# A change to a kernel

A Trainium2 kernel in raw Bass. Each change is traced through the code before it is run; then its result is given, and at the end why.

## The inputs

From the reference program:

~~~python
D_MODEL = 1024
BATCH = 1
SEQ = 128
DEPTH = 1
DEC_BATCH = 1
DEC_SEQ = 128
PAST_LEN = 128
GRID_W = 64
D_S5 = 768
S5_H = 16
N_S5_GROUPS = D_S5 // S5_H
S5_STATE = 64
D_FNET = D_MODEL - D_S5
N_FNET_GROUPS = 4
FNET_GW = D_FNET // N_FNET_GROUPS
N_EXPERTS = 32
TOP_K = 4
D_FF = D_MODEL
SWIGLU_LIMIT = 7.0
SWIGLU_ALPHA = 1.702
RMS_EPS = 1e-6
DT_MIN = 1e-3
DT_MAX = 1e-1
POS_TEMP = 10000.0
kernel_name = 'hymba_s5_fnet_moe_diffusion_step'
_drawn_inputs = setup_inputs
def setup_inputs(seed: int = 0) -> dict:
    key = jax.random.key(seed)
    ks = jax.random.split(key, 32)
    f32 = jnp.float32
    def nrm(k, shape, scale):
        return scale * jax.random.normal(k, shape, f32)
    G, P, H, E, D = N_S5_GROUPS, S5_STATE, S5_H, N_EXPERTS, D_MODEL
    lam_im = jnp.broadcast_to(jnp.pi * jnp.arange(P, dtype=f32), (DEPTH, 2, G, P)) + nrm(ks[7], (DEPTH, 2, G, P), 0.01)
    return {
        'x_prompt': nrm(ks[0], (BATCH, SEQ, D), 1.0),
        'x_sample': nrm(ks[1], (DEC_BATCH, DEC_SEQ, D), 1.0),
        'c': nrm(ks[2], (DEC_BATCH, D), 1.0),
        'state_s5_re': nrm(ks[3], (DEC_BATCH, DEPTH, 2, G, P), 0.3),
        'state_s5_im': nrm(ks[4], (DEC_BATCH, DEPTH, 2, G, P), 0.3),
        'c_ctx': nrm(ks[5], (D,), 1.0),
        'w_ada': nrm(ks[6], (DEPTH, D, 6 * D), D ** -0.5),
        'b_ada': nrm(ks[8], (DEPTH, 6 * D), 0.01),
        'norm1_g': 1.0 + nrm(ks[9], (DEPTH, D), 0.02),
        'w_in': nrm(ks[10], (DEPTH, D, D), D ** -0.5),
        's5_lam_re': -0.5 + nrm(ks[11], (DEPTH, 2, G, P), 0.01),
        's5_lam_im': lam_im,
        's5_log_dt': jax.random.uniform(ks[12], (DEPTH, 2, G), f32, math.log(DT_MIN), math.log(DT_MAX)),
        's5_b_re': nrm(ks[13], (DEPTH, 2, G, P, H), (2 * H) ** -0.5),
        's5_b_im': nrm(ks[14], (DEPTH, 2, G, P, H), (2 * H) ** -0.5),
        's5_c_re': nrm(ks[15], (DEPTH, 2, G, H, P), (2 * P) ** -0.5),
        's5_c_im': nrm(ks[16], (DEPTH, 2, G, H, P), (2 * P) ** -0.5),
        's5_d': nrm(ks[17], (DEPTH, D_S5), 1.0),
        's5_w_glu': nrm(ks[18], (DEPTH, D_S5, D_S5), D_S5 ** -0.5),
        'w_fnet': nrm(ks[19], (DEPTH, N_FNET_GROUPS, FNET_GW, FNET_GW), FNET_GW ** -0.5),
        'w_out': nrm(ks[20], (DEPTH, D, D), D ** -0.5),
        'norm2_g': 1.0 + nrm(ks[21], (DEPTH, D), 0.02),
        'w_router': nrm(ks[22], (DEPTH, D, E), D ** -0.5),
        'b_router': nrm(ks[23], (DEPTH, E), 0.01),
        'w_gate': nrm(ks[24], (DEPTH, E, D, D_FF), D ** -0.5),
        'b_gate': nrm(ks[25], (DEPTH, E, D_FF), 0.01),
        'w_up': nrm(ks[26], (DEPTH, E, D, D_FF), D ** -0.5),
        'b_up': nrm(ks[27], (DEPTH, E, D_FF), 0.01),
        'w_down': nrm(ks[28], (DEPTH, E, D_FF, D), D_FF ** -0.5),
        'b_down': nrm(ks[29], (DEPTH, E, D), 0.01),
        'norm_f_g': 1.0 + nrm(ks[30], (D,), 0.02),
    }
def setup_inputs(seed=0):
    import zlib
    import numpy as np
    out = dict(_drawn_inputs(seed))
    spreads = {}
    factors = {'s5_lam_re': 3.835,
     'b_router': 3.139,
     'b_gate': 8.0,
     'b_up': 8.0,
     'b_down': 8.0,
     'norm_f_g': 2.764}
    for name, (base, spread) in spreads.items():
        noise = np.random.default_rng([zlib.crc32(name.encode()), seed]).standard_normal(out[name].shape)
        drawn = base * np.exp(spread * noise) if base else spread * noise
        out[name] = __import__('jax').numpy.asarray(drawn.astype(out[name].dtype))
    for name, factor in factors.items():
        out[name] = (out[name] * factor).astype(out[name].dtype)
    return out
~~~

## The kernel

This version passes the check below. Parts that the changes do not touch are left out, as marked.

~~~python
import math
from contextlib import ExitStack
import numpy as np
import concourse.bass as bass
from concourse import mybir
F32 = mybir.dt.float32
BF16 = mybir.dt.bfloat16
I32 = mybir.dt.int32
ALU = mybir.AluOpType
ACT = mybir.ActivationFunctionType
AX = mybir.AxisListType
P = 128
D = 1024
L = 128
KD = D // P
CH = 4
NC = L // CH
G = 48
NP = G // 2
HS = 16
ST = 64
DS5 = G * HS
NCT = DS5 // P
TC = 2 * NC
# ... lines 25 to 28 left out
HALF = 512
QU = D // 4
MODW = 256
# ... lines 32 to 37 left out
NSLOT = 12
SCRATCH = 1024
_C = {}
# ... lines 41 to 46 left out
def constant_tile(w_fnet):
# ... lines 48 to 52 left out
    ssel = np.zeros((P, P))
# ... lines 54 to 92 left out
def laid_out(x):
# ... lines 94 to 111 left out
    down = x['w_down'].reshape(1, NE, 4, P, 2, D).transpose(0, 1, 3, 2, 4, 5).reshape(1, NE, D, D)
    return [("constants", constant_tile(x['w_fnet'])), ("positions", position_table()),
            ("tokens", token_rows(x['x_prompt'][0], x['x_sample'][0])), ("params", params), ("b", bt), ("c", ct),
            ("rows", rows), ("skip", skip.reshape(2, HS, NP * HS)), ("w_ada", w_ada), ("w_in5", by_partition(x['w_in'][0][:, :DS5], KD)),
            ("w_inf", by_partition(x['w_in'][0][:, DS5:], KD)),
            ("w_glu", by_partition(w_glu, NCT)), ("w_out", by_partition(w_out, KD)),
            ("biases", np.tile(biases, (3, 1))), ("w_router", by_partition(x['w_router'][0], KD)),
            ("b_router", x['b_router']), ("w_gate", x['w_gate']), ("w_up", x['w_up']), ("w_down", down),
            ("norm_f_g", np.tile(x['norm_f_g'], (P, 1)))]
def build(nc, cst_d, pos_d, x_d, params_d, b_d, c_d, rows_d, skip_d, w_ada, w_in5, w_inf, w_glu, w_out, biases, w_router,
          b_router, w_gate, w_up, w_down, norm_f_g, y_prompt, y_sample, new_re, new_im):
    ctx = ExitStack()
    with ctx:
        BASE = 128 + SCRATCH
        SLOT = 4 * D * 4
        RING = BASE
        A_OFF = RING + 3 * SLOT
        B_OFF = A_OFF + 25344
        C_OFF = B_OFF + 24576
        W_OFF = C_OFF + 24576
        D_OFF = W_OFF + 18432
        U_OFF = D_OFF + 30720
        X_OFF = RING + 11 * SLOT
        HT_OFF = X_OFF + 8192
        F_OFF = RING + NSLOT * SLOT
        def at(name, off, shape, dt=F32):
            n = int(np.prod(shape[1:])) * (2 if dt == BF16 else 4)
            assert off + n <= 229344, name
            return nc.alloc_sbuf_tensor_at(name, shape, dt, offset=off)
        ring = [at(f"ring{i}", RING + i * SLOT, [P, 4, D]) for i in range(NSLOT)]
# ... lines 142 to 147 stand in the diff
        pos = at("pos", B_OFF + 12288, [P, 2, D])
        h_tok = at("h_tok", B_OFF + 12288, [P, 2, D])
        uc = at("uc", B_OFF + 12288, [64, G, CH, HS])
        KK = at("KK", B_OFF, [P, 5, NP, HS])
        ufT = at("ufT", B_OFF + 7680, [P, 2, 2, L])
        Zs = at("Zs", B_OFF + 9728, [P, 2, 2, 256])
        braw = at("braw", B_OFF, [96, 3, D])
# ... lines 155 to 159 left out
        w5 = at("w5", RING, [P, KD, DS5])
        wfn = at("wfn", RING + KD * DS5 * 4, [P, KD, D - DS5])
        rb = at("rb", RING, [P, 3, D])
        h_mid = at("h_mid", RING + 12288, [P, D])
        bb = at("bb", W_OFF, [P, 2, G, 3, HS])
        wglu = at("wglu", W_OFF, [P, NCT, DS5])
        ca = at("ca", D_OFF, [P, 2, 5, G, HS])
        wout = at("wout", RING + SLOT, [P, KD, D])
        U = at("U", U_OFF, [P, NP, TC])
        scan_p = at("scan_p", U_OFF + 6144, [P, 2, 2 * G])
        x_tok = at("x_tok", X_OFF, [P, 2, D])
        sc = at("sc", HT_OFF, [P, 16, G])
        Ap = at("Ap", HT_OFF + 3072, [P, 2, 5, G])
        P4 = at("P4", HT_OFF + 4992, [P, 2, CH, G])
        hT = at("hT", HT_OFF, [P, KD, 256])
        ycT = at("ycT", HT_OFF, [P, KD, 256])
        PT = at("PT", F_OFF, [P, 256])
        Fj = at("Fj", F_OFF + 1024, [P, 2, CH, G])
# ... lines 178 to 184 stand in the diff
        CO = F_OFF + 8192 + 6144
        cst = at("cst", CO, [P, CW])
        CB = CO + _C["triu"][0] * 4
        otmp = at("otmp", CO + _C["ccbd"][0] * 4, [P, HALF])
        selT = at("selT", CB, [P, 2 * P])
        Xs = at("Xs", CB + 1024, [P, QU])
# ... lines 191 to 194 left out
        MD = CO + CW * 4
        mod = at("mod", MD, [P, 6 * MODW])
# ... lines 197 to 202 left out
        modT2 = at("modT2", CB + 1536, [P, 2, KD, 2])
# ... lines 204 to 206 left out
        wrs = at("wrs", MD, [P, KD, 2, NE])
        GA = MD + 6 * MODW * 4
        fso = at("fso", GA + 1856, [G, 2, P])
        gains = at("gains", GA, [P, 2, MODW])
# ... lines 211 to 227 left out
        wrt = at("wrt", GA + 3584 + 224, [P, KD, NE])
# ... lines 229 to 232 left out
        gfs = at("gfs", RING + HOME[0][0][0] * SLOT, [P, D])
        yo = at("yo", RING + SLOT, [P, 2, D])
        sq_end = at("sq_end", RING + SLOT + 8192, [P, 4, HALF])
        def C(name, rows=slice(None)):
            a, b = _C[name]
            return cst[rows, a:b]
        ps = ctx.enter_context(nc.psum_tensor("ps", [P, 8, HALF], F32))
        mods_dram = nc.dram_tensor("mod_rows_kept", [2, 3, D], F32, kind="Internal").ap()
        S = {}
        def sem(name):
            if name not in S:
                S[name] = ctx.enter_context(nc.semaphore(name))
# ... lines 245 to 252 stand in the diff
        for n_, k_ in STAGES:
            first[n_] = len(bank_of)
            for i_ in range(k_ if isinstance(k_, int) else len(k_)):
                b_ = len(bank_of) % NB if isinstance(k_, int) else k_[i_]
                bank_of.append(b_)
                turn_of.append(uses[b_])
                uses[b_] += 1
        bank_full = sem("bank_full")
        bank_drained = [sem(f"bank_drained{b}") for b in range(8)]
        def bank(stage, i=0):
            return ps[:, bank_of[first[stage] + i], :]
        def claim(pe, stage, i=0):
            n = first[stage] + i
            if turn_of[n]:
                pe.wait_ge(bank_drained[bank_of[n]], turn_of[n])
            return bank(stage, i)
        def filled(eng, stage, i=0):
            eng.wait_ge(bank_full, first[stage] + i + 1)
            return bank(stage, i)
        def drained(ins, stage, i=0):
            ins.then_inc(bank_drained[bank_of[first[stage] + i]], 1)
        def emptied(eng, stage, i=0):
            n = first[stage] + i
            eng.wait_ge(bank_drained[bank_of[n]], turn_of[n] + 1)
        OUT = [[ps[:, dq, tau * QU:(tau + 1) * QU] for dq in range(4)] for tau in range(2)]
        def out_half(h):
# ... lines 279 to 296 stand in the diff
        def mod_bank(j):
            b, col = ((5, 0), (7, 0), (6, 0), (6, 1), (7, 0), (5, 0))[j]
            return ps[:, b, col * MODW:(col + 1) * MODW]
        block = ctx.enter_context(nc.Block())
        def tok_rows(j, s):
            b = (j % 2) * 64 + s * 32
            return slice(b, b + 32), j // 2
# ... lines 304 to 316 left out
        def tile_of(turn, m, k):
            a, b = HOME[turn][m]
            return (ring[a] if k < 4 else ring[b])[:, k % 4] if apart(turn, m) else pairs[a][:, k]
        def whole(w):
            return w.rearrange("(p k) c -> p (k c)", k=KD)
# ... lines 322 to 330 left out
        def _(sp):
            def load(dst, src, s):
                sp.dma_start(dst, src).then_inc(sem(s), 16)
            def early(unit):
                h, turn = early_home[unit], early_turn[unit]
                if turn:
                    sp.wait_ge(early_used[h], turn)
                sp.dma_start(early_tile(unit)[:, :, :].rearrange("p k c -> p (k c)"), w_ada[unit[0], unit[1]])\
                    .then_inc(early_in[h], 16)
            load(PT[:, :], params_d, "params_in")
            load(cst[:, :], cst_d, "cst_in")
            load(x_tok[:, :, :].rearrange("p t d -> p (t d)"), x_d, "x_in")
            sp.wait_ge(sem("cleared"), 1)
            for j in range(2):
                load(pos[64 * j + 32:64 * j + 64, :, :].rearrange("p t d -> p (t d)"), pos_d[j], "pos_in")
            early((1, 0))
            early((1, 1))
            load(Bt[:, :, :, :].rearrange("p r g h -> p (r g h)"), b_d, "b_in")
            sp.wait_ge(sem("cleared"), 4)
# ... lines 350 to 360 stand in the diff
                load(skip[r0:r0 + 16, :, :].rearrange("p k h -> p (k h)"), skip_d[g2], "skip_in")
            load(wrt[:, :, :].rearrange("p k e -> p (k e)"), w_router, "route_in")
            sp.wait_ge(early_used[SPARE], 1)
# ... lines 364 to 370 stand in the diff
            for unit in ((4, 1), (5, 0), (5, 1)):
                early(unit)
            sp.wait_ge(sem("KK_ready"), 4)
            for jj in range(CH):
                lags(sp, 1, jj, 0, jj, 1, 5 - jj, "T_in")
# ... lines 376 to 379 left out
            load(wglu[:, :, :].rearrange("p k c -> p (k c)"), w_glu, "wglu_in")
            sp.wait_ge(bank_full, first["yf"] + 1)
            load(brt[:, :], b_router, "route_in")
            sp.wait_ge(sem("T_in"), 16 * N_T)
            sp.wait_ge(sem("T_half_in"), 16 * N_T)
            load(braw[:, :, :].rearrange("p n d -> p (n d)"), biases, "braw_in")
            for i in (1, 2):
                sp.wait_ge(early_used[i], seen[i])
            load(wout[:, :, :].rearrange("p k c -> p (k c)"), w_out, "wout_in")
# ... lines 389 to 393 left out
            def load_half(w, turn, b):
                sp.dma_start(ring[HOME[turn][2][b]][:, :, :].rearrange("p k c -> p (k c)"), half(w, b))\
# ... lines 396 to 401 left out
            sp.wait_ge(early_used[0], seen[0])
# ... lines 403 to 406 left out
            sp.wait_ge(bank_full, first["y"] + 3)
            prefetch(0, 0)
            sp.wait_ge(sem("bias_ready"), 1)
            sp.wait_ge(bank_full, first["zT"] + 3)
# ... lines 411 to 414 left out
            sp.wait_ge(bank_full, first["o3"] + 1)
# ... lines 416 to 419 left out
            sp.wait_ge(bank_full, first["lg1"] + 1)
# ... lines 421 to 456 left out
            for k in range(4):
                sp.dma_start(ring[HOME[1][2][1]][:, k, :],
# ... lines 459 to 464 left out
        def loc_out(copy, b, i, d):
            kb, r, g2 = i // 4, i // 2 % 2, i % 2
            at0, rows = g2 * G + 16 * kb, slice(64 * d, 64 * d + 64)
            chunks = b[rows].rearrange("p (c x) -> p c x", x=16)
            return copy(SL[rows, 1:NC + 1, r, at0:at0 + 16], chunks[:, ::-1, :] if d else chunks)
        def uc_out(copy, b, tau, n, jj):
            return copy(uc[:, 24 * n:24 * n + 24, 2 * tau + jj, :],
                        b[64 * jj:64 * jj + 64, 0:384].rearrange("p (g h) -> p g h", h=HS))
        def zt_out(copy, b, kb):
            return copy(zT[:, 2 * kb:2 * kb + 2, :].rearrange("p g (j x) -> p j g x", j=CH),
                        b.rearrange("p (j g x) -> p j g x", j=CH, g=2))
        def one_stream(a, s):
            return a.rearrange("p (a s c) -> p a s c", s=2, c=NC)[:, :, s, :]
        def state_rows(copy, t, d):
            rows = slice(64 * d, 64 * d + 64)
            chunks = slice(NC - 1 - t, NC - 5 - t if t < NC - 4 else None, -1) if d else slice(t, t + 4)
            return copy(SC[rows, :, :, :, :].rearrange("p r g k (s c) -> p (r g k s) c", c=NC)[:, :, chunks],
                        SL[rows, t:t + 4, :, :].rearrange("p t r x -> p (r x) t"))
        @block.gpsimd
        def _(pool):
            pool.memset(pos[:, :, :], 0.0).then_inc(sem("cleared"), 1)
# ... lines 486 to 493 stand in the diff
            for g2 in range(2):
                r0 = 64 * g2 + 32
                pool.tensor_tensor(KK[r0:r0 + 16, 0, :, :], KK[r0:r0 + 16, 0, :, :], skip[r0:r0 + 16, :, :], ALU.add)\
                    .then_inc(sem("skip_added"), 1)
            for jj in range(CH):
# ... lines 499 to 504 left out
            pool.tensor_tensor(mod[:, 4 * MODW:5 * MODW], mod[:, 4 * MODW:5 * MODW], gains[:, 1, :], ALU.mult)\
                .then_inc(sem("gs2_ready"), 1)
            pool.wait_ge(sem("mT_ready"), 1)
            for s in range(2):
                pool.tensor_tensor(wrs[:, :, s, :], wrt[:, :, :], modT2[:, 1, :, s].unsqueeze(2).broadcast_to([P, KD, NE]),
                                   ALU.mult).then_inc(sem("wrs_ready"), 1)
            pool.wait_ge(sem("rb_in"), 16 * 4)
            for tau in range(2):
                if tau:
                    pool.wait_ge(sem("h2_ready"), 2)
                    for b_ in range(2):
                        h = slice(b_ * HALF, (b_ + 1) * HALF)
# ... lines 517 to 521 left out
                for b_ in range(2):
                    pool.wait_ge(sem("hr_ready"), 2 if tau == 0 else 3 + b_)
                    h = slice(b_ * HALF, (b_ + 1) * HALF)
                    natural = lambda a: a.rearrange("p (r kk k) -> p r kk k", kk=4, k=2)
                    by_k = h2[:, tau, :].rearrange("p (kk r k) -> p r kk k", kk=4, k=2)[:, 64 * b_:64 * b_ + 64]
                    pool.tensor_tensor(by_k, natural(h_mid[:, h]), natural(rb[:, 1, h]), ALU.add)\
# ... lines 528 to 532 left out
        def _(pe):
            ident = C("ident")
# ... lines 535 to 537 left out
            def full(ins):
                ins.then_inc(bank_full, 1)
            def mod_half(j, b_):
                out = mod_bank(j)
                w = early_wait(pe, (j, b_))
                for k in range(4):
# ... lines 544 to 555 stand in the diff
                for q in range(4):
                    ins = pe.matmul(out[32 * q:32 * q + 32, :], ident[:, 32 * q:32 * q + 32], mod[:, j * MODW:(j + 1) * MODW],
                                    start=False, stop=True, skip_group_check=True)
                ins.then_inc(sem("mod_filled"), 1)
            def gt_bank(r, stage, i, at):
                b = claim(pe, stage, i)
                for n in range(4):
                    k = 4 * at + n
                    ins = tr(b[:, n * P:(n + 1) * P], gm[:, r, 2 * k:2 * k + 2, :, :].rearrange("p g j h -> p (g j h)"))
                full(ins)
            def turn_rows(b, j):
                for k in range(2):
                    c0 = j * MODW + k * P
                    ins = tr(b[:, k * P:(k + 1) * P], mod[:, c0:c0 + P])
                return ins
            pe.wait_ge(sem("cst_in"), 16)
            b = claim(pe, "m12")
            for t in range(2):
                wf = C("wfbd")[:, t * P:(t + 1) * P]
                pe.matmul(b[:, t * 256:t * 256 + P], C("ccbd"), wf, start=True, stop=True)
                ins = pe.matmul(b[:, t * 256 + P:(t + 1) * 256], C("nscbd"), wf, start=True, stop=True)
            full(ins)
            pe.wait_ge(sem("cs_ready"), 1)
            mod_half(1, 0)
            mod_half(1, 1)
            pe.wait_ge(sem("h_ready"), 2)
            for i in range(4):
                b = claim(pe, "hT", i)
                for k in range(2):
                    for tau in range(2):
# ... lines 586 to 619 stand in the diff
                b = claim(pe, "U", i)
                for n in range(8):
# ... lines 622 to 627 stand in the diff
            for kb in range(3):
                for r in range(2):
                    banks = [claim(pe, "loc", 4 * kb + 2 * r + g2) for g2 in range(2)]
                    for n in range(8):
                        k = 8 * kb + n
                        for g2 in range(2):
                            rows = slice(64 * g2, 64 * g2 + 64)
                            o = banks[g2].rearrange("p (c n s) -> p n s c", n=8, s=2)
                            ins = pe.matmul(o[:, n], GT[rows, r, k, :], U[rows, k, :].rearrange("p (s c) -> p s c", c=NC),
                                            start=True, stop=True)
                            if n == 7:
                                full(ins)
            mod_half(2, 1)
            mod_half(3, 0)
            pe.wait_ge(sem("wfn_in"), 16)
            b = claim(pe, "uf")
            for t in range(2):
                for k in range(KD):
                    ins = pe.matmul(b[:, t * 256:(t + 1) * 256], wfn[:, k, t * P:(t + 1) * P], hT[:, k, :],
                                    start=(k == 0), stop=(k == KD - 1))
            full(ins)
            mod_half(3, 1)
# ... lines 650 to 652 left out
            m12 = cst[:, _C["ccbd"][0]:_C["ccbd"][0] + 512]
            for s in range(2):
                b = claim(pe, "Z", s)
# ... lines 656 to 710 left out
            turn_rows(ps[:, 7, 256:512], 4).then_inc(sem("mT_full"), 1)
# ... lines 712 to 721 left out
            pe.matmul(ps[0:2, 6, 0:NE], C("ones", slice(0, 1))[:, 0:2], brt[:, :], start=False, stop=True,
                      skip_group_check=True).then_inc(sem("lgr_full"), 1)
# ... lines 724 to 798 left out
            def gather(r):
                pe.wait_ge(sem("sel_ready"), r + 1)
                for tau in range(2):
                    for dq in range(4):
                        ins = pe.matmul(pX[32 * dq:32 * dq + 32, :], sel[:, tau, :],
                                        h2[:, tau, dq * QU:(dq + 1) * QU], start=(tau == 0), stop=(tau == 1),
                                        skip_group_check=True)
# ... lines 806 to 836 left out
            def expert_round(R, pair, turn, last=False, bound=None):
# ... lines 838 to 873 left out
                for k in range(KD):
# ... lines 875 to 878 left out
                    for dq in range(4):
                        ins = pe.matmul(pY[32 * dq:32 * dq + 32, :], actT[:, k % 2, (k // 2) * 32:(k // 2) * 32 + 32],
                                        tile_of(turn, 2, k)[:, dq * QU:(dq + 1) * QU], start=False, stop=(k == KD - 1),
                                        skip_group_check=True)
                    if k % 4 == 3:
                        ins.then_inc(unit_used[2 + k // 4], 1)
            for bb_ in range(8):
                if uses[bb_]:
                    pe.wait_ge(bank_drained[bb_], uses[bb_])
# ... lines 888 to 906 left out
        def _(act):
            def copy_signal(dst, src, stage, i, s):
                drained(act.copy(dst, src), stage, i)
                emptied(act, stage, i)
                act.sem_inc(sem(s), 1)
# ... lines 912 to 918 left out
            act.wait_ge(sem("pos_added"), 1)
            for tau in range(2):
                act.activation(h_tok[:, tau, :], x_tok[:, tau, :], ACT.Square, scale=D ** -0.5, accum_out=ss[:, tau:tau + 1])\
                    .then_inc(sem("ss_ready"), 1)
            act.wait_ge(sem("ss_ready"), 2)
            act.activation(ss[:, 4:6], ss[:, 0:2], ACT.Sqrt, bias=EPS).then_inc(sem("rms_ready"), 1)
            act.wait_ge(sem("powers"), 1)
            act.copy(P4[0:64, :, :, :], Ap[0:64, :, 3::-1, :]).then_inc(sem("P4_ready"), 1)
            act.copy(P4[64:128, :, :, :], Ap[64:128, :, 0:4, :]).then_inc(sem("P4_ready"), 1)
            act.wait_ge(sem("rs_ready"), 1)
            for tau in range(2):
                act.mul(h_tok[:, tau, :], x_tok[:, tau, :], ss[:, 6 + tau:7 + tau]).then_inc(sem("h_ready"), 1)
            copy_signal(cst[:, _C["ccbd"][0]:_C["ccbd"][0] + 512], filled(act, "m12"), "m12", 0, "m12_ready")
            act.copy(Aj[0:64, :, :, :], Ap[0:64, :, 1:5, :]).then_inc(sem("tables_laid"), 1)
            act.copy(Aj[64:128, :, :, :], Ap[64:128, :, 4:0:-1, :]).then_inc(sem("tables_laid"), 1)
            def per_stream(a):
                return a.rearrange("p (k g) -> p g k", g=2).unsqueeze(3).broadcast_to([P, 2, NP, 2])
            def a4(x, r):
                return a4c[:, x, r, :].rearrange("p (g k s) -> p g k s", g=2, s=2)
            act.copy(a4(0, 0), per_stream(Ap[:, 0, 4, :])).then_inc(sem("tables_laid"), 1)
# ... lines 939 to 984 stand in the diff
                copy_signal(U[:, 8 * i:8 * i + 8, :], b.rearrange("p (k x) -> p k x", x=TC), "U", i, "U_ready")
            for i in range(12):
                loc_out(act.copy, filled(act, "loc", i), i, 0).then_inc(sem("loc_ready_act"), 1)
            def mod_sum(j):
                act.wait_ge(sem("mod_filled"), max(j, 3) + 1)
                act.activation(mod[:, j * MODW:(j + 1) * MODW], mod_bank(j), ACT.Identity, bias=1.0 if j == 4 else 0.0)\
                    .then_inc(sem("mod_sums"), 1)
            act.wait_ge(sem("ca_ready"), 1)
            b = filled(act, "uf")
            for t in range(2):
                ins = act.copy(ufT[:, t, :, :].rearrange("p s (j c) -> p s j c", c=NC),
                               b[:, t * 256:(t + 1) * 256].rearrange("p (j s c) -> p s j c", s=2, c=NC))
            drained(ins, "uf")
            emptied(act, "uf")
            act.sem_inc(sem("ufT_ready"), 1)
            def lay_states(t, halves=(0, 1)):
                act.wait_ge(sem("state"), t + 3)
                for d in halves:
                    state_rows(act.copy, t, d).then_inc(sem("states_laid"), 1)
            lay_states(0)
            for s in range(2):
                b = filled(act, "Z", s)
                copy_signal(Zs[:, s, :, :], b.rearrange("p (t x) -> p t x", x=256), "Z", s, "Zs_ready")
            for i in range(4):
                b = filled(act, "K", i)
                copy_signal(KK[:, :, 6 * i:6 * i + 6, :].rearrange("p m k h -> p k m h"),
                            b[:, 0:480].rearrange("p (k m h) -> p k m h", m=5, h=HS), "K", i, "KK_ready")
# ... lines 1012 to 1024 left out
            for kb in range(3):
                b = filled(act, "y", kb)
                drained(act.activation(Zg[:, kb, :, :].rearrange("p j (k h) -> p k j h", h=HS),
# ... lines 1028 to 1039 left out
            for kb in range(3):
                b = filled(act, "zT", kb)
                drained(zt_out(act.copy, b, kb), "zT", kb)
                emptied(act, "zT", kb)
                act.sem_inc(sem("zT_ready"), 1)
            act.copy(lgr[:, NE:NE + 2], C("eye", slice(0, 2))[:, 0:2]).then_inc(sem("lgr_ready"), 1)
            act.wait_ge(sem("lgr_full"), 1)
            act.copy(lgr[:, 0:NE], ps[0:2, 6, 0:NE]).then_inc(sem("lgr_ready"), 1)
            for i in range(3):
                if i == 2:
                    act.wait_ge(sem("lgc_full"), 1)
                    act.copy(lgc[:, :], ps[:, 6, 256:256 + NE + 2]).then_inc(sem("lgc_ready"), 1)
                b = filled(act, "glu", i)
                drained(act.activation(ycT[:, 2 * i:2 * i + 2, :], b.rearrange("p (t x) -> p t x", x=256), ACT.Sigmoid),
# ... lines 1054 to 1058 left out
            act.copy(gate2[0][:, :], b[:, 0:QU]).then_inc(sem("gate2_ready"), 1)
            drained(act.copy(gate2[1][:, :], b[:, QU:2 * QU]), "g2")
# ... lines 1061 to 1069 left out
            def norm2(tau):
# ... lines 1071 to 1074 left out
                act.activation(ss[:, 4 + tau:5 + tau], ss[:, tau:tau + 1], ACT.Sqrt, bias=EPS).then_inc(sem("rms_ready"), 1)
            def scale_row(tau):
                act.wait_ge(sem("rs_ready"), tau + 2)
                for b_ in range(2):
                    h = slice(b_ * HALF, (b_ + 1) * HALF)
                    act.wait_ge(sem("hg_ready"), 1 if tau == 0 else 2 + b_)
                    act.mul(h_mid[:, h], h_mid[:, h], ss[:, 6 + tau:7 + tau]).then_inc(sem("hr_ready"), 1)
# ... lines 1082 to 1089 left out
            for dq in range(4):
                act.wait_ge(bank_drained[dq], uses[dq])
# ... lines 1092 to 1095 left out
            def empty_x(r):
                act.wait_ge(sem("gathered"), r + 1)
                act.copy(Xs[:, :], pX).then_inc(sem("Xs_ready"), 1)
            empty_x(0)
            act.wait_ge(sem("X_turned"), 1)
            act.copy(XT[:, :, :], pT.rearrange("p (n x) -> p n x", x=P)).then_inc(sem("XT_ready"), 1)
            act.wait_ge(sem("tables"), 1)
            total = act.value_load(tbl[0:1, 2 * NRT + NE:2 * NRT + NE + 1], min_val=NE, max_val=NR)
            with act.Fori(0, total) as R:
                act.wait_ge(sem("gcl_ready"), R + 1)
                act.activation(sgm[:, :], gcl[:, :], ACT.Sigmoid, scale=1.702).then_inc(sem("sgm_ready"), 1)
# ... lines 1107 to 1113 left out
            for tau in range(2):
                for h in range(2):
                    if h or tau:
                        act.wait_ge(sem("xg_ready"), 2 * tau + h)
                    act.activation(sq_end[:, 2 * tau + h, :].rearrange("p (q c) -> p q c", q=2), out_half(h)[:, :, tau, :], ACT.Square,
                                   scale=D ** -0.5, accum_out=rsm[:, tau, h:h + 1]).then_inc(sem("ss_ready"), 1)
                act.wait_ge(sem("ms_ready"), tau + 1)
                act.activation(ss[:, 4 + tau:5 + tau], ss[:, tau:tau + 1], ACT.Sqrt, bias=EPS).then_inc(sem("rms_ready"), 1)
# ... lines 1122 to 1127 left out
        def _(dve):
            n_ = [0]
            def link(ins):
                n_[0] += 1
                ins.then_inc(sem("dve_chain"), 1)
                dve.wait_ge(sem("dve_chain"), n_[0])
# ... lines 1134 to 1154 left out
            dve.wait_ge(sem("cleared"), 2)
# ... lines 1156 to 1169 left out
            def cmul(ore, oim, ar, ai, br, bi, t):
# ... lines 1171 to 1175 left out
                tt(oim, oim, t, ALU.add)
            dve.wait_ge(sem("x_in"), 16)
            dve.wait_ge(sem("pos_in"), 32)
            tt(x_tok[:, :, :], x_tok[:, :, :], pos[:, :, :], ALU.add)
            dve.sem_inc(sem("pos_added"), 1)
# ... lines 1181 to 1184 left out
            link(dve.tensor_scalar(v(12), A(0, 1), -1.0, None, ALU.add))
# ... lines 1186 to 1190 left out
            tt(v(13), v(13), v(5), ALU.add)
            tt(v(13), v(13), v(10), ALU.mult)
            tt(v(14), A(1, 1), v(0), ALU.mult)
            tt(v(5), v(12), li, ALU.mult)
            tt(v(14), v(14), v(5), ALU.subtract)
            tt(v(14), v(14), v(10), ALU.mult)
# ... lines 1197 to 1234 stand in the diff
            dve.sem_inc(sem("gm_ready"), 1)
            dve.wait_ge(sem("c_in"), 32)
            dve.wait_ge(sem("tables_laid"), 6)
            four = [P, CH, G, HS]
            ar, ai = (Aj[:, r, :, :].unsqueeze(3).broadcast_to(four) for r in range(2))
            cr, ci = (ca[:, r, 0, :, :].unsqueeze(1).broadcast_to(four) for r in range(2))
# ... lines 1241 to 1256 left out
            for i in range(12):
                link(loc_out(dve.tensor_copy, filled(dve, "loc", i), i, 1))
                dve.wait_ge(sem("loc_ready_act"), i + 1)
                dve.sem_inc(bank_drained[bank_of[first["loc"] + i]], 1)
            def both(step):
                return SL[:, step, :, :]
            for step in range(NC):
# ... lines 1264 to 1266 left out
                dve.tensor_tensor(both(step + 1), both(step + 1), scan_p[:, :, :], ALU.add).then_inc(sem("state"), 1)
# ... lines 1268 to 1284 left out
            def residual(tau, dh, stage, i=0):
# ... lines 1286 to 1288 left out
                dve.sem_inc(bank_drained[bank_of[first[stage] + i]], 1)
# ... lines 1290 to 1296 left out
            def logits(tau):
# ... lines 1298 to 1302 left out
                dve.sem_inc(bank_drained[bank_of[first[f"lg{tau}"]]], 1)
# ... lines 1304 to 1321 left out
            dve.sem_inc(bank_drained[bank_of[first["xT2"]]], 1)
# ... lines 1323 to 1340 left out
            dve.sem_inc(bank_drained[bank_of[first["rk"]]], 1)
# ... lines 1342 to 1347 left out
            dve.sem_inc(bank_drained[bank_of[first["cu"]]], 1)
# ... lines 1349 to 1360 left out
            dve.sem_inc(bank_drained[bank_of[first["tb"]]], 1)
# ... lines 1362 to 1382 left out
            with dve.Fori(0, total) as R:
# ... lines 1384 to 1408 left out
                dve.scalar_tensor_tensor(out=g2x[:, :], in0=gate2[1][:, :], scalar=slot_s[:, 1:2], in1=g2x[:, :],
                                         op0=ALU.mult, op1=ALU.add).then_inc(sem("g2x_ready"), 1)
# ... lines 1411 to 1415 left out
            def with_gain(tau, h):
                cols = slice(h * HALF, (h + 1) * HALF)
                dve.tensor_tensor(yo[:, tau, cols].rearrange("p (q c) -> p q c", q=2), out_half(h)[:, :, tau, :],
                                  gfs[:, cols].rearrange("p (q c) -> p q c", q=2), ALU.mult).then_inc(sem("xg_ready"), 1)
# ... lines 1420 to 1454 left out
~~~

## The check

Each version is built for the chip and then run in the instruction-level simulator with its race detector on. The run must end, and the outputs must be finite and agree with the reference within bounds. A version can fail by a data race, a semaphore race, a deadlock, NaN or inf, wrong values, a read of memory that it has not written, or a refusal by the build. The simulator fills memory that was never written with NaN and refuses most reads of bytes that still belong to an earlier tile.

## Change 1, to the kernel above

~~~diff
--- before.py
+++ after.py
@@ -142,6 +142,7 @@
         HOME = (((9, 10), (5, 6), (3, 4)), ((7, 8), (1, 2), (11, 0)))
         pairs = {a: at(f"pair{a}", RING + a * SLOT, [P, KD, D]) for a in (1, 3, 5, 7, 9)}
         spare = at("spare", D_OFF, [P, 4, D])
+        spare_w = at("spare_w", W_OFF, [P, 4, D])
         gm = at("gm", A_OFF, [P, 2, G, CH, HS])
         SL = at("SL", A_OFF, [P, NC + 1, 2, 2 * G])
         prod = at("prod", B_OFF, [P, G, CH, HS])
@@ -178,7 +179,9 @@
         Aj = at("Aj", F_OFF + 2560, [P, 2, CH, G])
         a4c = at("a4c", F_OFF + 4096, [P, 2, 2, 2 * G])
         scan_w = at("scan_w", F_OFF + 5632, [P, 2, 2, 2 * G])
-        modT1 = at("modT1", F_OFF, [P, 2, KD, 2])
+        scale_cols = at("scale_cols", F_OFF, [P, 2 * KD])
+        shift_cols = at("shift_cols", F_OFF + 64, [P, 48])
+        shift_u = at("shift_u", U_OFF, [P, 384])
         h2 = at("h2", F_OFF, [P, 2, D])
         Bt = at("Bt", F_OFF + 8192, [P, 2, G, HS])
         bias3 = at("bias3", F_OFF + 8192, [96, 3, D], BF16)
@@ -245,8 +248,9 @@
             return S[name]
         N_T = 10
         NB = 5
-        STAGES = (("m12", 1), ("hT", 4), ("gt0", (6, 0)), ("m1T", (7,)), ("u0", (0, 1)), ("gt0b", (2, 3, 4, 5)), ("gt1", 6),
-                  ("u1", 2), ("U", 3), ("loc", 12), ("uf", 1), ("Z", 2), ("K", 4), ("yf", 1), ("y", 3), ("fin", 1),
+        STAGES = (("m12", (0,)), ("hT", (1, 2, 3, 4)), ("m1T", (7,)), ("gt0a", (2, 3)), ("m1Tb", (7,)), ("gt0b", (4, 6)), ("su", (5,)),
+                  ("gt0c", (2, 3)), ("u0", (0, 1)), ("u1a", (4,)), ("gt1", (2, 3, 6, 2, 3, 6)), ("u1b", (5,)), ("U", 3),
+                  ("loc", 12), ("uf", 1), ("Z", 2), ("K", 4), ("yf", 1), ("y", 3), ("fin", 1),
                   ("zT", 3), ("glu", (2, 3, 4)), ("g2", (7,)), ("o", (0, 1, 2)), ("xT0", (5, 6)), ("lg0", (4,)), ("xT1", (5,)),
                   ("o3", (3,)), ("xT2", (6,)), ("lg1", (7,)), ("rk", (5,)), ("cu", (7,)), ("tb", (4,)))
         first, bank_of, turn_of, uses = {}, [], [], [0] * 8
@@ -279,18 +283,18 @@
             return ps[:, 2 * h:2 * h + 2, :].rearrange("p q (t c) -> p q t c", t=2)
         pG, pU, pX, pY = (ps[:, b, 0:QU] for b in (4, 5, 6, 7))
         pA, pS, pT = (ps[:, b, QU:2 * QU] for b in (4, 5, 6))
-        SPARE = 3
-        EARLY = (((1, 0), 0), ((1, 1), 1), ((0, 0), 2), ((0, 1), SPARE), ((2, 0), 2), ((2, 1), 0), ((3, 0), 2), ((3, 1), 0),
+        SPARE, SPARE_W = 3, 4
+        EARLY = (((1, 0), 2), ((1, 1), SPARE), ((0, 0), SPARE_W), ((0, 1), 2), ((2, 0), 2), ((2, 1), 0), ((3, 0), 2), ((3, 1), 0),
                  ((4, 0), 2), ((4, 1), 1), ((5, 0), 0), ((5, 1), 2))
-        early_home, early_turn, seen = {}, {}, [0] * 4
+        early_home, early_turn, seen = {}, {}, [0] * 5
         for u_, h_ in EARLY:
             early_home[u_], early_turn[u_] = h_, seen[h_]
             seen[h_] += 1
-        early_in = [sem(f"early_in{i}") for i in range(4)]
-        early_used = [sem(f"early_used{i}") for i in range(4)]
+        early_in = [sem(f"early_in{i}") for i in range(5)]
+        early_used = [sem(f"early_used{i}") for i in range(5)]
         def early_tile(unit):
             h = early_home[unit]
-            return spare if h == SPARE else ring[h]
+            return spare if h == SPARE else spare_w if h == SPARE_W else ring[h]
         def early_wait(eng, unit):
             eng.wait_ge(early_in[early_home[unit]], 16 * (early_turn[unit] + 1))
             return early_tile(unit)
@@ -350,11 +354,10 @@
             for s in range(2):
                 load(mod[s:P:32, :], rows_d[:, 0:6 * MODW], "rows_in")
                 load(gains[s:P:32, :, :].rearrange("q n i -> q (n i)"), rows_d[:, 6 * MODW:8 * MODW], "rows_in")
+            for h in range(2):
+                load(w5[:, 4 * h:4 * h + 4, :].rearrange("p k c -> p (k c)"), w_in5[:, 4 * h * DS5:4 * (h + 1) * DS5], f"w5_in{h}")
             early((0, 0))
             early((0, 1))
-            for h in range(2):
-                sp.wait_ge(early_used[h], 1)
-                load(w5[:, 4 * h:4 * h + 4, :].rearrange("p k c -> p (k c)"), w_in5[:, 4 * h * DS5:4 * (h + 1) * DS5], f"w5_in{h}")
             load(wfn[:, :, :].rearrange("p k c -> p (k c)"), w_inf, "wfn_in")
             for g2 in range(2):
                 r0 = 64 * g2 + 32
@@ -364,7 +367,7 @@
             for r in range(2):
                 load(ca[:, r, 0, :, :].rearrange("p g h -> p (g h)"), c_d[:, r * G * HS:(r + 1) * G * HS], "c_in")
             early((2, 0))
-            sp.wait_ge(bank_full, first["u1"] + 2)
+            sp.wait_ge(bank_full, first["u1b"] + 1)
             for unit in ((2, 1), (3, 0), (3, 1), (4, 0)):
                 early(unit)
             sp.wait_ge(bank_full, first["uf"] + 1)
@@ -486,8 +489,9 @@
             pool.memset(cs[:, :], 0.0).then_inc(sem("cleared"), 1)
             pool.memset(mod[:, :], 0.0).then_inc(sem("cleared"), 1)
             pool.memset(gains[:, :, :], 0.0).then_inc(sem("cleared"), 1)
-            pool.wait_ge(sem("pos_added"), 1)
-            pool.wait_ge(sem("Fj_ready"), 1)
+            pool.wait_ge(sem("mod_rows"), 1)
+            pool.memset(shift_cols[:, :], 0.0).then_inc(sem("cleared"), 1)
+            pool.wait_ge(early_used[SPARE_W], 1)
             pool.memset(bb[:, :, :, :, :], 0.0).then_inc(sem("cleared"), 1)
             pool.wait_ge(sem("skip_in"), 32)
             pool.wait_ge(sem("KK_ready"), 4)
@@ -544,12 +548,12 @@
                     kk = 4 * b_ + k
                     for q in range(4):
                         ins = pe.matmul(out[32 * q:32 * q + 32, :], cs[:, 2 * kk:2 * kk + 32],
-                                        w[:, k, q * MODW:(q + 1) * MODW], start=(kk == 0), stop=(kk == 7 and j < 2),
+                                        w[:, k, q * MODW:(q + 1) * MODW], start=(kk == 0), stop=(kk == 7 and j == 1),
                                         skip_group_check=True)
                 ins.then_inc(early_used[early_home[j, b_]], 1)
                 if b_ == 0:
                     return
-                if j < 2:
+                if j == 1:
                     pe.wait_ge(early_used[early_home[j, b_]], early_turn[j, b_] + 1)
                     pe.sem_inc(sem("mod_filled"), 1)
                     return
@@ -586,34 +590,51 @@
                         ins = tr(b[:, k * 256 + tau * P:k * 256 + (tau + 1) * P],
                                  h_tok[:, tau, (2 * i + k) * P:(2 * i + k + 1) * P])
                 full(ins)
+            pe.wait_ge(sem("mod_rows"), 1)
+            b = claim(pe, "m1T")
+            full(turn_rows(b[:, 0:256], 1))
+            def project(n, tau, b, ready):
+                for k in range(KD):
+                    if tau == 0:
+                        if n == 0 and k % 4 == 0:
+                            pe.wait_ge(sem(f"w5_in{k // 4}"), 16)
+                        pe.wait_ge(sem(ready), 2 * k + 2)
+                    ins = pe.matmul(b[:, 0:384], hT[:, k, tau * P:(tau + 1) * P], w5[:, k, n * 384:(n + 1) * 384],
+                                    start=(k == 0), stop=(n == 1 and k == KD - 1), skip_group_check=True)
+                return ins
+            u0 = [claim(pe, "u0", tau) for tau in range(2)]
+            project(0, 0, u0[0], "hT_scaled")
             mod_half(0, 0)
+            project(0, 1, u0[1], "hT_scaled")
+            pe.wait_ge(sem("rows_in"), 16 * 4)
             mod_half(0, 1)
             pe.wait_ge(sem("gm_ready"), 1)
             for i in range(2):
-                gt_bank(0, "gt0", i, i)
-            pe.wait_ge(sem("mod_rows"), 2)
-            b = claim(pe, "m1T")
-            turn_rows(b[:, 0:256], 1)
-            full(turn_rows(b[:, 256:512], 0))
-            def project(n):
-                for tau in range(2):
-                    b = claim(pe, f"u{n}", tau)
-                    for k in range(KD):
-                        if n == 0 and tau == 0:
-                            if k % 4 == 0:
-                                pe.wait_ge(sem(f"w5_in{k // 4}"), 16)
-                            pe.wait_ge((sem("hT_act"), sem("hT_dve"))[k // 2 % 2], 2 * (k % 2 + 1) + 4 * (k // 4))
-                        ins = pe.matmul(b[:, 0:384], hT[:, k, tau * P:(tau + 1) * P], w5[:, k, n * 384:(n + 1) * 384],
-                                        start=(k == 0), stop=(k == KD - 1))
-                    full(ins)
-            project(0)
-            for i in range(4):
+                gt_bank(0, "gt0a", i, i)
+            pe.wait_ge(sem("shift_row"), 1)
+            b = claim(pe, "m1Tb")
+            full(turn_rows(b[:, 0:256], 0))
+            for i in range(2):
                 gt_bank(0, "gt0b", i, 2 + i)
+            b = claim(pe, "su")
+            pe.wait_ge(sem("shift_turned"), 1)
+            for kk in range(2):
+                for q in range(4):
+                    k = 2 * q + kk
+                    ins = pe.matmul(b[32 * q:32 * q + 32, 0:384], shift_cols[:, 2 * k:2 * k + 32], w5[:, k, 0:384],
+                                    start=(kk == 0), stop=(kk == 1), skip_group_check=True)
+            full(ins)
+            for i in range(2):
+                gt_bank(0, "gt0c", i, 4 + i)
+            pe.wait_ge(sem("shift_u_ready"), 1)
+            for tau in range(2):
+                full(pe.matmul(u0[tau][:, 0:384], C("ssel"), shift_u[:, :], start=False, stop=True, skip_group_check=True))
+            full(project(1, 0, claim(pe, "u1a"), "hT_shifted"))
             pe.wait_ge(sem("gm_ready"), 2)
             for i in range(6):
                 gt_bank(1, "gt1", i, i)
-            project(1)
-            pe.wait_ge(bank_drained[6], 1)
+            full(project(1, 1, claim(pe, "u1b"), "hT_shifted"))
+            emptied(pe, "gt1", 5)
             mod_half(2, 0)
             pe.wait_ge(sem("uc_ready"), 8)
             for i in range(3):
@@ -622,6 +643,8 @@
                     k = 8 * i + n
                     ins = tr(b[:, n * 64:(n + 1) * 64], uc[:, 2 * k:2 * k + 2, :, :].rearrange("p g j h -> p (g j h)"))
                 full(ins)
+            pe.wait_ge(bank_drained[6], 1)
+            mod_half(2, 0)
             pe.wait_ge(sem("U_ready"), 3)
             pe.wait_ge(sem("GT_ready"), 12)
             pe.wait_ge(sem("bb_ready"), 1)
@@ -939,46 +962,72 @@
             act.copy(a4(0, 1), per_stream(Ap[:, 0, 4, :])).then_inc(sem("tables_laid"), 1)
             act.copy(a4(1, 0), per_stream(Ap[:, 1, 4, :])).then_inc(sem("tables_laid"), 1)
             act.mul(a4(1, 1), per_stream(Ap[:, 1, 4, :]), -1.0).then_inc(sem("tables_laid"), 1)
+            def turned(stage, cols):
+                b = filled(act, stage)[:, 0:256].rearrange("p (k q r) -> p k q r", k=2, q=4)
+                drained(act.copy(cols.rearrange("p (q k s) -> p k q s", k=2, s=2), b[:, :, :, 0:2]), stage)
+                emptied(act, stage)
+            act.wait_ge(sem("tables_laid"), 6)
+            turned("m1T", scale_cols[:, :])
+            for k in range(KD):
+                b = filled(act, "hT", k // 2)[:, (k % 2) * 256:(k % 2 + 1) * 256]
+                for s in range(2):
+                    act.mul(one_stream(hT[:, k, :], s), one_stream(b, s), scale_cols[:, 2 * k + s:2 * k + s + 1]).then_inc(sem("hT_scaled"), 1)
+                if k % 2 == 1:
+                    act.wait_ge(sem("hT_scaled"), 2 * k + 2)
+                    act.sem_inc(bank_drained[bank_of[first["hT"] + k // 2]], 1)
             def gt_out(r, stage, i, at):
                 b = filled(act, stage, i)
                 drained(act.copy(GT[:, r, 4 * at:4 * at + 4, :], b.rearrange("p (k x) -> p k x", x=P)), stage, i)
                 emptied(act, stage, i)
                 act.sem_inc(sem("GT_ready"), 1)
             act.wait_ge(sem("tables_laid"), 6)
-            for i in range(2):
-                gt_out(0, "gt0", i, i)
-            act.wait_ge(sem("modT1_ready"), 2)
-            for k in (0, 1, 4, 5):
-                b = filled(act, "hT", k // 2)[:, (k % 2) * 256:(k % 2 + 1) * 256]
+            act.wait_ge(sem("cleared"), 6)
+            act.wait_ge(sem("gm_ready"), 1)
+            fwd, bwd = slice(0, 64), slice(64, 128)
+            for x in (0, 2):
+                act.copy(bb[fwd, 0, :, x, :], gm[fwd, 0, :, 3, :]).then_inc(sem("bb_laid"), 1)
+            for x in (1, 2):
+                act.copy(bb[bwd, 0, :, x, :], gm[bwd, 0, :, 0, :]).then_inc(sem("bb_laid"), 1)
+            def shift_columns(k):
                 for s in range(2):
-                    act.activation(one_stream(hT[:, k, :], s), one_stream(b, s), ACT.Identity, scale=modT1[:, 0, k, s:s + 1],
-                                   bias=modT1[:, 1, k, s:s + 1]).then_inc(sem("hT_act"), 1)
-                if k % 2 == 1:
-                    act.wait_ge(sem("hT_act"), 4 * (k // 4 + 1))
-                    act.sem_inc(bank_drained[bank_of[first["hT"] + k // 2]], 1)
-            def uc_halves(n):
-                for tau in range(2):
-                    b = filled(act, f"u{n}", tau)
-                    uc_out(act.copy, b, tau, n, 0).then_inc(sem("uc_ready"), 1)
-                    drained(uc_out(act.copy, b, tau, n, 1), f"u{n}", tau)
-                    emptied(act, f"u{n}", tau)
-                    act.sem_inc(sem("uc_ready"), 1)
-            uc_halves(0)
-            for i in range(4):
-                gt_out(0, "gt0b", i, 2 + i)
+                    x = one_stream(hT[:, k, :], s)
+                    act.activation(x, x, ACT.Identity, bias=shift_cols[:, 2 * k + s:2 * k + s + 1]).then_inc(sem("hT_shifted"), 1)
+            act.wait_ge(sem("mod_filled"), 2)
+            act.copy(mod[:, 0:MODW], mod_bank(0)).then_inc(sem("shift_row"), 1)
+            gt_out(0, "gt0a", 0, 0)
+            turned("m1Tb", shift_cols[:, 0:2 * KD])
+            act.sem_inc(sem("shift_turned"), 1)
+            gt_out(0, "gt0a", 1, 1)
+            shift_columns(0)
+            gt_out(0, "gt0b", 0, 2)
+            copy_signal(shift_u[:, :], filled(act, "su")[:, 0:384], "su", 0, "shift_u_ready")
+            gt_out(0, "gt0b", 1, 3)
+            for k in (1, 2):
+                shift_columns(k)
+            gt_out(0, "gt0c", 0, 4)
+            for k in (3, 4):
+                shift_columns(k)
+            gt_out(0, "gt0c", 1, 5)
+            for k in (5, 6, 7):
+                shift_columns(k)
+            def uc_halves(n, tau, stage, i):
+                b = filled(act, stage, i)
+                uc_out(act.copy, b, tau, n, 0).then_inc(sem("uc_ready"), 1)
+                drained(uc_out(act.copy, b, tau, n, 1), stage, i)
+                emptied(act, stage, i)
+                act.sem_inc(sem("uc_ready"), 1)
+            uc_halves(0, 0, "u0", 0)
+            uc_halves(0, 1, "u0", 1)
+            uc_halves(1, 0, "u1a", 0)
             for i in range(6):
                 gt_out(1, "gt1", i, i)
-            act.wait_ge(sem("cleared"), 5)
             act.wait_ge(sem("gm_ready"), 2)
-            fwd, bwd = slice(0, 64), slice(64, 128)
-            act.copy(bb[fwd, :, :, 0, :], gm[fwd, :, :, 3, :]).then_inc(sem("bb_laid"), 1)
-            act.copy(bb[bwd, :, :, 1, :], gm[bwd, :, :, 0, :]).then_inc(sem("bb_laid"), 1)
-            act.copy(bb[fwd, 0, :, 2, :], gm[fwd, 0, :, 3, :]).then_inc(sem("bb_laid"), 1)
-            act.copy(bb[bwd, 0, :, 2, :], gm[bwd, 0, :, 0, :]).then_inc(sem("bb_laid"), 1)
+            act.copy(bb[fwd, 1, :, 0, :], gm[fwd, 1, :, 3, :]).then_inc(sem("bb_laid"), 1)
+            act.copy(bb[bwd, 1, :, 1, :], gm[bwd, 1, :, 0, :]).then_inc(sem("bb_laid"), 1)
             act.mul(bb[fwd, 1, :, 2, :], gm[fwd, 1, :, 3, :], -1.0).then_inc(sem("bb_laid"), 1)
             act.mul(bb[bwd, 1, :, 2, :], gm[bwd, 1, :, 0, :], -1.0).then_inc(sem("bb_laid"), 1)
-            uc_halves(1)
-            act.wait_ge(sem("bb_laid"), 6)
+            uc_halves(1, 1, "u1b", 0)
+            act.wait_ge(sem("bb_laid"), 8)
             act.sem_inc(sem("bb_ready"), 1)
             for i in range(3):
                 b = filled(act, "U", i)
@@ -1197,38 +1246,22 @@
             dve.wait_ge(sem("P4_ready"), 2)
             bc = lambda a: a.unsqueeze(1).broadcast_to([P, CH, G])
             cmul(Fj[:, 0], Fj[:, 1], bc(v(13)), bc(v(14)), P4[:, 0], P4[:, 1], sc[:, 5:9, :])
-            dve.sem_inc(sem("Fj_ready"), 1)
             dve.wait_ge(sem("b_in"), 16)
             wr, wi = (Fj[:, r, :, :].rearrange("p j g -> p g j").unsqueeze(3).broadcast_to([P, G, CH, HS]) for r in range(2))
             br, bi = (Bt[:, r, :, :].unsqueeze(2).broadcast_to([P, G, CH, HS]) for r in range(2))
             def mod_rows(j, gain=None):
-                dve.wait_ge(sem("mod_filled"), (2, 1)[j])
+                dve.wait_ge(sem("mod_filled"), 1)
                 m = mod[:, j * MODW:(j + 1) * MODW]
                 tt(m, mod_bank(j), m, ALU.add)
                 if gain is not None:
                     link(dve.scalar_tensor_tensor(out=m, in0=m, scalar=1.0, in1=gains[:, gain, :], op0=ALU.add, op1=ALU.mult))
                 dve.sem_inc(sem("mod_rows"), 1)
+            dve.wait_ge(sem("rows_in"), 16 * 4)
+            mod_rows(1, 0)
             tt(gm[:, 0], wr, br, ALU.mult)
             tt(prod[:, :, :, :], wi, bi, ALU.mult)
-            dve.wait_ge(sem("rows_in"), 16 * 4)
-            mod_rows(1, 0)
             tt(gm[:, 0], gm[:, 0], prod[:, :, :, :], ALU.subtract)
             dve.sem_inc(sem("gm_ready"), 1)
-            mod_rows(0)
-            m1T = filled(dve, "m1T").rearrange("p (j k q r) -> p j k q r", j=2, k=2, q=4)
-            for j in range(2):
-                link(dve.tensor_copy(modT1[:, j, :, :].rearrange("p (q k) s -> p k q s", k=2), m1T[:, j, :, :, 0:2]))
-                dve.sem_inc(sem("modT1_ready"), 1)
-            dve.sem_inc(bank_drained[bank_of[first["m1T"]]], 1)
-            dve.wait_ge(sem("tables_laid"), 6)
-            for k in (2, 3, 6, 7):
-                b = filled(dve, "hT", k // 2)[:, (k % 2) * 256:(k % 2 + 1) * 256]
-                for s in range(2):
-                    dve.tensor_scalar(one_stream(hT[:, k, :], s), one_stream(b, s), modT1[:, 0, k, s:s + 1],
-                                      modT1[:, 1, k, s:s + 1], ALU.mult, ALU.add).then_inc(sem("hT_dve"), 1)
-                if k % 2 == 1:
-                    dve.wait_ge(sem("hT_dve"), 4 * (k // 4 + 1))
-                    dve.sem_inc(bank_drained[bank_of[first["hT"] + k // 2]], 1)
             tt(gm[:, 1], wr, bi, ALU.mult)
             tt(prod[:, :, :, :], wi, br, ALU.mult)
             tt(gm[:, 1], gm[:, 1], prod[:, :, :, :], ALU.add)
~~~

### Trace

1. The diff, in order.
 - `spare_w` is added at `W_OFF`, 16384 bytes.
 - `modT1` becomes `scale_cols` (at `F_OFF`), `shift_cols` (at `F_OFF + 64`) and `shift_u` (at `U_OFF`).
 - `STAGES` is reordered and its banks renumbered.
 - `EARLY` gets new homes, five semaphores each for `early_in` and `early_used`.
 - SP: the `w5` loads move up and lose their waits; the later wait becomes `first["u1b"] + 1`.
 - Pool: `shift_cols` memset, then `bb` memset behind `early_used[SPARE_W]`.
 - PE `mod_half`: the `j < 2` tests become `j == 1`.
 - PE main: projection split into `project(n, tau, ...)`, a `su` stage, `emptied(pe, "gt1", 5)` before `mod_half(2, 0)`.
 - PE after the U stage: `wait_ge(bank_drained[6], 1)` and `mod_half(2, 0)` are added.
 - ACT: `turned`, hT scaling, shifting, `bb` copies, `uc_halves`.
 - DVE: `mod_rows(0)`, `modT1` and the hT share are removed.

2. Space and aliases. `spare_w` takes 16384 of the 18432 bytes between `W_OFF` and `D_OFF`. Does the `bb` memset there meet the (0,0) load? Pool waits `early_used[SPARE_W]` at 1, posted by the last matmul of `mod_half(0, 0)`; that orders it. `scale_cols` takes 64 bytes and `shift_cols` 192, both inside the old `PT` region. Their writers follow `mod_rows` at 1, which DVE posts after its chained parameter work and `Fj`. `shift_u` covers 1536 bytes of `U`, which ACT writes only after the projections. These close.

3. Early loads. Home 2 holds, in order, (1,0) turn 0, (0,1) turn 1, (2,0) turn 2, (3,0) turn 3, (4,0) turn 4, (5,1) turn 5, so `seen[2]` is 6. `w5` (24576 bytes) and `wfn` (8192) exactly fill slots 0 and 1; no early unit lives there until `(2, 1)`, behind the `u1b` wait. The dropped waits on `w5` therefore guarded nothing that still exists.

4. Bank order. PE fills m12, hT x4, m1T, gt0a x2, m1Tb, gt0b x2, su, gt0c x2, u0 x2, u1a, gt1 x6, u1b, U. That is the order of `STAGES`, so each `filled` count names the intended stage. Bank 5 holds `mod_bank(0)` and then `su`: PE waits `shift_row`, posted by the ACT copy out of that bank. Bank 7 holds `mod_bank(1)` and then m1T: PE waits `mod_rows`. For u0, banks 0 and 1 stay open across other work; groups elsewhere are in other banks, and the closing `ssel` matmul has `start=False`. This closes.

5. Does `su` read unwritten columns? For k = 7 the slice is 14..45, and `shift_cols` has 48. ACT waits `cleared` at 6 (four earlier memsets, `shift_cols`, `bb`) before `turned("m1Tb", ...)`, and PE waits `shift_turned`. All the columns are written.

6. Is there a cycle? ACT's `cleared` wait needs `mod_half(0, 0)`, which follows `project(0, 0, ...)`, which needs `hT_scaled`, posted by ACT before that wait. `gm_ready` at 1 needs DVE only. `mod_filled` at 2 needs `mod_half(0, 1)`, whose load needs `early_used[2]` at 1, posted by `mod_half(1, 0)`. The in-place shifting of hT starts after `mod_filled` at 2, so after `project(0, 1, ...)` on the in-order PE. No cycle appears.

7. The call `mod_half(2, 0)`. The context line after `emptied(pe, "gt1", 5)` still stands, and the next hunk adds another `mod_half(2, 0)` after the U transposes. Both are executed. Is the second one harmless? Its matmuls restart at `kk == 0` with `start=True`, so with the same weights bank 6 would get the same partial sum, and for `b_ == 0` the function returns before touching `mod_filled`. The question is whether ring[2] still holds (2,0).

8. Counts on home 2. `mod_half(1, 0)` takes `early_used[2]` to 1, `mod_half(0, 1)` to 2, the first `mod_half(2, 0)` to 3. SP, after `bank_full` reaches `first["u1b"] + 1`, runs `for unit in ((2, 1), (3, 0), (3, 1), (4, 0))`. Unit (2,1) has turn 0 on home 0 and goes out at once. Unit (3,0) waits `early_used[2]` at 3, met by the first call, and its DMA starts writing ring[2].

9. The second call waits `early_in[2]` at `16 * (2 + 1)` = 48, long since met by (2,0)'s load. Its other guards are `uc_ready` at 8, `U` claims and `bank_drained[6]` at 1; none of them holds SP back. So PE reads `w[:, k, ...]` of ring[2] while the (3,0) DMA may be writing it. No wait orders the two: the DMA needs only count 3, and the reads need only 48. The Trainium skill's DMA page states that only the full completion increment shows that the data has landed, and this read waits for no increment of (3,0).

10. The same line does more. It raises `early_used[2]` to 4 before `mod_half(3, 0)` has run. SP's (4,0) waits for 4 on that semaphore, after (3,1), which itself waits on home 0's (2,1). In program order `mod_half(2, 1)` and `mod_half(3, 0)` follow the loc matmuls, so (4,0) may overwrite ring[2] while (3,0) is being read, a second unordered pair. All increments of this semaphore come from PE in program order, so the surplus shows as unordered memory accesses and not as competing increments of `early_used[2]`.

11. Could values fail first? If the second call read (3,0)'s weights, `mod_bank(2)` would be wrong. The detector would meet the unordered read and write of ring[2] in mid-run, before any output comparison. Nothing found earlier stops the run.

12. Weighing: the rest of the rework closes on printed waits. The duplicated `mod_half(2, 0)` reads a slot already released to the next load, on every schedule without an ordering wait. The forecast is a data race on ring[2] between the SP load of (3,0) and the PE reads.

Verdict before the run: it fails with a data race (chance of passing: 4 in 100).

### Result

The version failed with a data race.

~~~text
RaceCondition: Single-core race (core 0)
READ(ring2_51) without proper synchronization with prior op WRITE(ring2_51) that updates early_in2 to 64, but this READ only waited on early_in2 >= 48. The prior op is SDMA packets on HWDGE queue of SP (qSPDynamicHW) engines 0,1,2,3,4,5,6,7,8,9,10,11,12,13,14,15 (#24 on engine 0).
Prior Instruction I-192 :  SP DMACopy wait:S[early_used2]>=3 out=[dt.float32@ring2_51_set:[[4096, 128], [1, 4096]]] in=[dt.float32@in_w_ada_set+3145728:[[4096, 128], [1, 4096]]] queue=qSPDynamicHW mode=Copy oob_is_err=True cce_op=AluOpType.bypass single_packet=False ant_dge_precooked=True  update:S[early_in2]+=16
Current Instruction I-702 :  PE Matmult wait:S[early_in2]>=48 out=[dt.float32@ps_set+3072:[[4096, 32], [1, 256]]] in=[dt.float32@ring2_51_set:[[4096, 128], [1, 256]], dt.float32@cs_147_set:[[46, 128], [1, 32]]] start_tensor_calc=True stop_tensor_calc=False tile_size=(128, 32) tile_position=(0, 0) 
~~~

## Trying a fix

Steps 7 to 9 found this fault. I-192 is the (3,0) load: offset 3145728 is six units of 524288, released at early_used2 >= 3 and raising early_in2 to 64. I-702 is the added second mod_half(2, 0): it waits 48 and writes bank 6 (3072).

~~~diff
--- before.py
+++ after.py
@@ -644,6 +644,4 @@
                     ins = tr(b[:, n * 64:(n + 1) * 64], uc[:, 2 * k:2 * k + 2, :, :].rearrange("p g j h -> p (g j h)"))
                 full(ins)
-            pe.wait_ge(bank_drained[6], 1)
-            mod_half(2, 0)
             pe.wait_ge(sem("U_ready"), 3)
             pe.wait_ge(sem("GT_ready"), 12)
~~~

One call per unit remains, so home 2 is released six times, equal to seen[2], and (4,0) again waits for mod_half(3, 0). The kept call stands behind emptied for gt1, which asks three drains of bank 6, the right count, where the deleted wait asked only one. No later stage before mod_half(2, 1) uses bank 6. The risk is a second fault in the large rework that the race hid, chiefly in left-out lines. Chance of passing: 88 in 100.

The patched version passed the check.

The passing run confirms that the duplicate call was the whole fault in the simulator; the patched version was not run on a chip. The patch cures it: the only reads of (2,0) now come before count 3. It gives up one placement, the call after the U transposes, and keeps the other, behind `emptied(pe, "gt1", 5)`. The six releases in the forecast count calls for (4,0) and (5,1) in left-out lines. No printed line repeats the slip.

## Why change 1 failed

The code's own rule decides: a count of `early_used` hands the tile to the next turn, so every read of a unit must come before the count that releases it. `mod_half` posts that count at each call, so it may run once for a unit. The added call reads after the release. On a chip the values could be wrong (not run): the restarted sum could take wholly or partly (3,0)'s weights, and the Trainium skill's DMA page says only the full increment shows landed data.

The trace in hindsight. Steps 7 to 9 decided it: the surviving context line, home 2's turns, and the wait of 48 against a slot released at 3. The message adds the 64 that the trace did not name.

Step 6 is false in one phrase, "needs DVE only": `gm_ready` comes after `mod_rows(1, 0)`, which waits `mod_filled` at 1 from PE, and after DVE's waits for `P4_ready` at 2 from ACT and for `b_in` at 16 and `rows_in` at 64 from SP. ACT posts `P4_ready` before its waits for `cleared` at 6 and `gm_ready`. PE posts `mod_filled` at the end of `mod_half(1, 1)`, before `project(0, 0, ...)`, so no cycle follows.

Step 2's close on `PT` leans on parameter lines left out. Step 10's second pair, (4,0) against (3,0), was not reported by a run; the patched version lacks it, since there count 4 comes only from `mod_half(3, 0)`. The passing run bears out the rest of the rework in the simulator.

To carry over. When a change moves a call that consumes a ring slot and posts its release count, check that the old call is gone: a second call reads under an outdated fill count and posts a release too many.
